# A change to a kernel

A Trainium2 kernel in raw Bass. Each change is traced through the code before it is run; then its result is given, and at the end why.

## The inputs

From the reference program:

~~~python
D_MODEL = 1024
BATCH = 1
SEQ = 512
DEPTH = 1
GRID_W = 64
CTX_LEN = 256
D_MIX = D_MODEL
HEAD_DIM = 64
RW_W = D_MIX // 4
RW_H = RW_W // HEAD_DIM
RW_DH = HEAD_DIM
RW_LW = 64
RW_LA = 64
RW_LG = 128
NA_W = D_MIX // 2
NA_H = NA_W // HEAD_DIM
NA_KR = 8
NA_KC = 16
SC_W = D_MIX - RW_W - NA_W
SC_K = 3
PEER_H = 8
PEER_NKEYS = 128
PEER_N = PEER_NKEYS * PEER_NKEYS
PEER_DQ = 256
PEER_TOPK = 16
PEER_CHUNK = 128
NORM_EPS = 1e-6
GN_EPS = 64e-5
NEG_INF = -1e30
IN_SPLITS = (RW_W, RW_W, RW_W, 2 * RW_LW, 2 * RW_LA, RW_LG, NA_W, NA_W, NA_W, SC_W, SC_W, SC_W)
D_IN = sum(IN_SPLITS)
DEPTH_2 = 2
MEM_LEN = 256
ROPE_THETA = 10000.0
BLOCK = 128
SWA_HEADS = 8
SWA_KV_HEADS = 2
SWA_WINDOW = 128
MLA_HEADS = 8
MLA_Q_RANK = 384
MLA_KV_RANK = 256
MLA_NOPE_DIM = 64
MLA_ROPE_DIM = 32
MLA_V_DIM = 64
A_Q = SWA_HEADS * HEAD_DIM
A_KV = SWA_KV_HEADS * HEAD_DIM
EVEN_IN = A_Q + 2 * A_KV + MLA_Q_RANK + MLA_KV_RANK + MLA_ROPE_DIM
DIL_HEADS = D_MODEL // HEAD_DIM
X_HEADS = 4
def setup_inputs(seed=0):
    out = dict(first_inputs(seed))
    for name, value in second_inputs(seed + 1).items():
        if name != "x":
            out[name + "_2"] = value
    return out
def setup_inputs(seed=0):
    import zlib
    import numpy as np
    out = dict(_drawn_inputs(seed))
    spreads = {}
    factors = {'norm1_g': 6.08,
     'norm2_g': 8.0,
     'rw_w_up': 8.0,
     'rw_a0': 8.0,
     'rw_a_up': 2.726,
     'rw_k_k': 8.0,
     'rw_k_a': 8.0,
     'rw_lnx_g': 8.0,
     'na_rpb': 8.0,
     'l0_mix_norm_2': 8.0,
     'l0_sinks_2': 8.0,
     'l0_q_norm_2': 8.0,
     'l0_kv_norm_2': 8.0,
     'l0_x_norm_2': 8.0,
     'l0_mem_norm_2': 8.0,
     'l0_ffn_norm_2': 6.38,
     'l1_mix_norm_2': 8.0,
     'l1_x_norm_2': 8.0,
     'l1_mem_norm_2': 8.0,
     'l1_ffn_norm_2': 19.692,
     'final_norm_2': 7.886}
    for name, (base, spread) in spreads.items():
        noise = np.random.default_rng([zlib.crc32(name.encode()), seed]).standard_normal(out[name].shape)
        drawn = base * np.exp(spread * noise) if base else spread * noise
        out[name] = jnp.asarray(drawn.astype(out[name].dtype))
    for name, factor in factors.items():
        out[name] = (out[name] * factor).astype(out[name].dtype)
    return out
~~~

## The kernel

This version passes the check below. Parts that the changes do not touch are left out, as marked.

~~~python
from contextlib import ExitStack
import numpy as np
import concourse.bass as bass
from concourse import mybir
F32 = mybir.dt.float32
U32 = mybir.dt.uint32
I32 = mybir.dt.int32
ACT = mybir.ActivationFunctionType
ALU = mybir.AluOpType
AX = mybir.AxisListType.X
P = 128
D = 1024
# ... lines 13 to 22 left out
    def __init__(self, sem, step=1):
        self.sem, self.step, self.value, self.at = sem, step, 0, {}
    def up(self, key):
        self.value += self.step
        assert self.at.setdefault(key, self.value) == self.value, key
        return self.sem, self.step
# ... lines 29 to 36 left out
    def wait_ge(self, signal, key):
        if not self.counting:
            v = signal.at[key]
            if self.met.get(signal, 0) < v:
                self.met[signal] = v
                self.e.wait_ge(signal.sem, v)
    def up(self, signal, key=None):
        self.steps += 1
        self.latest = signal, (self.steps if key is None else key)
        return signal.up(self.latest[1])
# ... lines 47 to 49 left out
    def claim(self, place, signal, key):
        if place in self.over:
            self.wait_ge(*self.over[place])
        self.over[place] = signal, key
# ... lines 54 to 71 left out
def columns(w, c0, n):
    return w.rearrange("(c p) n -> p c n", p=P)[:, :, c0:c0 + n]
# ... lines 74 to 76 left out
def constants():
# ... lines 78 to 98 left out
    c["cols"] = np.stack([np.tile(f64, 4), inv96, np.full(P, 1e-6), np.full(P, 64e-5),
# ... lines 100 to 109 left out
    c0 = np.clip(ci - 8, 0, 48)
    ok = ((cj >= c0) & (cj < c0 + 16))
# ... lines 112 to 148 left out
def memory(k, A, PS):
    C = k.C
    k.bank = [PS[:, 512 * b:512 * b + 512] for b in range(8)]
# ... lines 152 to 155 left out
    for name in ("ident", "ones", "headones", "flip", "rot64", "rot96", "cols"):
        k.K[name] = A.take(C[name].shape[1])
    k.ident, k.ones, k.headones = k.K["ident"], k.K["ones"], k.K["headones"]
    k.EPS = k.K["cols"][:, 2:3]
# ... lines 160 to 195 left out
def attention_memory(a, A, width):
    a.S = [A.take(width) for _ in range(2)]
    a.PT = [A.take(width) for _ in range(2)]
    a.O = [A.take(P) for _ in range(TT)]
# ... lines 200 to 238 left out
    S, na = k.S, k.na
# ... lines 240 to 245 left out
def prelude_sp(k, p):
    S, I, na = k.S, k.I, k.na
# ... lines 248 to 255 left out
    for name in ("ones", "cols", "headones", "flip", "rot64", "rot96"):
# ... lines 257 to 277 left out
    S = k.S
# ... lines 279 to 315 left out
def prelude_act(k, p):
    S = k.S
    for tag, dst, n in (("x", k.XT, T), ("ctx", k.HC, TC)):
        for c in range(0, DC, 2):
            p.wait_ge(S.transposes_filled, (tag, c))
            p.e.activation(dst[:, c, :], k.bank[c][:, 0:n], ACT.Copy).then_inc(*p.up(S.act_transposed, (tag, c)))
# ... lines 322 to 331 left out
    for j, (tag, r, n) in enumerate((("lat", k.rstd, T), ("ctx", k.rstd_ctx, TC))):
        p.wait_ge(S.norm_filled, tag)
        p.e.activation(r, k.bank[2 + j][:, 0:n], ACT.Sqrt, scale=1.0 / D, bias=k.EPS).then_inc(*p.up(S.norm_root, tag))
    for g in range(ADA):
        p.wait_ge(S.ada_filled, g)
        p.e.activation(k.ada_out[0:2, T * g:T * g + T], k.bank[4 + g % 2][0:2, :], ACT.Copy).then_inc(*p.up(S.ada_rows, g))
    p.wait_ge(S.gains_ready, 1)
    for j, (tag, x) in enumerate((("lat", k.HT), ("ctx", k.HC))):
        for c in range(0, DC, 2):
            p.wait_ge(S.normed, (tag, c))
            p.e.activation(x[:, c, :], x[:, c, :], ACT.Identity, bias=k.mod[:, c, j:j + 1],
                           scale=k.gains[j][:, c:c + 1]).then_inc(*p.up(S.act_scaled, (tag, c)))
def prelude_dve(k, p):
    S, na = k.S, k.na
# ... lines 346 to 353 left out
    for tag, src, dst, r in (("lat", k.XT, k.HT, k.rstd), ("ctx", k.HC, k.HC, k.rstd_ctx)):
        p.wait_ge(S.norm_root, tag)
        p.e.reciprocal(r, r).then_inc(*p.up(S.vector_step))
# ... lines 357 to 373 left out
    S, na = k.S, k.na
# ... lines 375 to 380 left out
    S = k.S
# ... lines 382 to 396 left out
    S = k.S
# ... lines 398 to 404 left out
    S = k.S
# ... lines 406 to 416 left out
def load_w(k, p, slot, pieces, key):
    p.claim(("w", slot), k.S.proj_filled, key)
    for j, (c0, w, n, src) in enumerate(pieces):
        p.e.dma_start(k.W[slot][:, 0:n, c0:c0 + w], src).then_inc(
# ... lines 421 to 431 left out
def attention_order(a):
# ... lines 433 to 436 left out
    for u in range(n):
# ... lines 438 to 440 left out
        elif u % 2 == 0:
# ... lines 442 to 446 left out
        if u:
            yield "output", u - 1
# ... lines 449 to 455 left out
    yield "output", n - 1
# ... lines 457 to 465 left out
    S, m = k.S, units[first][4].shape[1]
# ... lines 467 to 478 left out
def attention_pe(k, p, a):
    S = k.S
    run(a.prep_pe(k, p, a, 0))
    barrier(k, p, a.name + "<")
    for i in range(a.n):
        work = Work(a.prep_pe(k, p, a, i + 1) if i + 1 < a.n else None)
        units = a.units(i)
        for step, u in attention_order(a):
            key = a.name, i, u
            if step == "project":
                work.advance(u)
                continue
            if step == "rest":
                run(work.steps)
                continue
            if step == "next":
                work.to_qk()
                continue
            if step == "values":
                a.values_pe(k, p, a, i)
                continue
            tile, c0, w, qa, ka, va, bias, sink = units[u]
# ... lines 501 to 504 left out
            elif step == "weights":
# ... lines 506 to 514 left out
            elif step == "output":
                p.wait_ge((S.act_weights, S.dve_weights)[u % 2], key)
                p.wait_ge(S.values_ready, a.values_at(i))
                p.claim(("bank", a.out), S.output_scaled, key)
# ... lines 519 to 522 left out
                ins.then_inc(*p.up(S.output_filled, key))
            elif step == "store":
                p.wait_ge(S.output_scaled, key)
                p.claim(("bank", a.store), (S.act_stored, S.dve_stored)[tile % 2], key)
                p.e.transpose(k.bank[a.store][:, 0:P], a.O[tile], k.ident).then_inc(*p.up(S.store_filled, key))
    barrier(k, p, a.name + ">")
def attention_act(k, p, a):
    S = k.S
    run(a.prep_act(k, p, a, 0))
    barrier(k, p, a.name + "<")
    for i in range(a.n):
        work = Work(a.prep_act(k, p, a, i + 1) if i + 1 < a.n else None)
        units = a.units(i)
        for step, u in attention_order(a):
            key = a.name, i, u
            if step == "project":
                work.advance(u)
                continue
            if step == "rest":
                run(work.steps)
                continue
            if step == "next":
                work.to_qk()
                continue
            if step == "values":
                a.values_act(k, p, a, i)
                continue
            tile, c0, w, qa, ka, va, bias, sink = units[u]
            m, nb = ka.shape[1], 0 if bias is None else bias.shape[1]
            if step == "scores":
                group, s, cols = a.scores[u % len(a.scores)], a.S[u % 2], a.small[:, u % 4, :]
                low = cols[:, 0:1]
# ... lines 555 to 558 left out
                if nb:
                    last = nb == m and sink is None
                    p.e.activation(s[:, 0:nb], s[:, 0:nb], ACT.Exp, bias=low, scale=-1.0, accum_out=cols[:, 2:3]).then_inc(
                        *(p.up(S.weights_exp, key) if last else p.up(S.scalar_step)))
                if nb < m:
                    c = 3 if nb else 2
                    p.e.activation(s[:, nb:m], k.PS[:, group[0] * 512 + nb:group[0] * 512 + m], ACT.Exp, bias=low, scale=-1.0,
                                   accum_out=cols[:, c:c + 1]).then_inc(*p.up(S.weights_exp, key))
                if sink is not None:
                    p.e.activation(cols[:, 3:4], sink, ACT.Exp, bias=low, scale=-1.0).then_inc(*p.up(S.weights_exp, key))
            elif step == "weights" and u % 2 == 0:
                group = a.weights[u % len(a.weights)]
                old = before(a, i, u, 2)
                if old:
                    p.wait_ge(S.output_filled, old)
                p.wait_ge(S.weights_filled, key)
                p.e.activation(a.PT[0][:, 0:m], k.PS[:, group[0] * 512:group[0] * 512 + m],
                               ACT.Copy).then_inc(*p.up(S.act_weights, key))
            elif step == "store" and tile % 2 == 0:
                p.wait_ge(S.store_filled, key)
                p.e.activation(a.dst(i, tile), k.bank[a.store][:, 0:P], ACT.Copy).then_inc(*p.up(S.act_stored, key))
    barrier(k, p, a.name + ">")
def attention_dve(k, p, a):
    S = k.S
# ... lines 583 to 585 left out
    for i in range(a.n):
        work = Work(a.prep_dve(k, p, a, i + 1) if i + 1 < a.n else None)
        units = a.units(i)
        for step, u in attention_order(a):
            key = a.name, i, u
            if step == "project":
                work.advance(u)
                continue
            if step == "rest":
                run(work.steps)
                continue
            if step == "next":
# ... lines 598 to 601 left out
                continue
            if step == "values":
                continue
            tile, c0, w, qa, ka, va, bias, sink = units[u]
            m, nb = ka.shape[1], 0 if bias is None else bias.shape[1]
            cols = a.small[:, u % 4, :]
            low = cols[:, 0:1]
            if step == "scores":
# ... lines 610 to 616 left out
                if nb:
                    last = nb == m and sink is None
                    p.e.tensor_tensor_reduce(out=s[:, 0:nb], in0=ps[:, 0:nb], in1=bias, scale=1.0, scalar=FAR, op0=ALU.add,
                                             op1=ALU.min, accum_out=low).then_inc(
                                                 *p.up(S.scores_low if last else S.scores_biased, key))
                if nb < m:
                    c = 1 if nb else 0
                    p.e.tensor_reduce(cols[:, c:c + 1], ps[:, nb:m], AX, ALU.min).then_inc(
                        *(p.up(S.vector_step) if nb else p.up(S.scores_low, key)))
                    if nb:
                        p.in_order()
                        p.e.tensor_tensor(low, low, cols[:, 1:2], ALU.min).then_inc(*p.up(S.scores_low, key))
# ... lines 629 to 631 left out
            elif step == "weights" and u % 2 == 1:
                group = a.weights[u % len(a.weights)]
                old = before(a, i, u, 2)
                if old:
                    p.wait_ge(S.output_filled, old)
# ... lines 637 to 639 left out
            elif step == "output":
                p.wait_ge(S.weights_exp, key)
                if sink is not None or 0 < nb < m:
                    p.e.tensor_tensor(cols[:, 2:3], cols[:, 2:3], cols[:, 3:4], ALU.add).then_inc(*p.up(S.vector_step))
                p.in_order()
                p.e.reciprocal(cols[:, 4:5], cols[:, 2:3]).then_inc(*p.up(S.vector_step))
                p.in_order()
                if c0 == 0 and i:
                    p.wait_ge(S.store_filled, (a.name, i - 1, a.end_of(tile)))
                p.wait_ge(S.output_filled, key)
                p.e.tensor_scalar(a.O[tile][:, c0:c0 + w], k.bank[a.out][:, 0:w], cols[:, 4:5], None,
                                  ALU.mult).then_inc(*p.up(S.output_scaled, key))
            elif step == "store" and tile % 2 == 1:
                p.wait_ge(S.store_filled, key)
# ... lines 654 to 682 left out
def tokens_act(k, p, b, v_t, blocks, key):
    p.wait_ge(k.S.values_filled, key)
    p.e.activation(v_t, k.bank[b][:, 0:blocks * P].rearrange("p (k n) -> p k n", n=P),
                   ACT.Copy).then_inc(*p.up(k.S.values_ready, key))
def rotary_act(k, p, m, raw, b, scale, key, former=None, n=T):
# ... lines 688 to 690 left out
    p.e.activation(raw[0:m, :], k.bank[b][0:m, 0:n], ACT.Copy,
                   **({} if scale is None else dict(scale=scale))).then_inc(*p.up(k.S.raw_ready, key))
def rotary_pe(k, p, m, rot, raw, b, key, n=T):
# ... lines 694 to 697 left out
def rotary_dve(k, p, m, raw, parts, cos, sin, b, key, n=T):
# ... lines 699 to 704 left out
def na_bias_pe(k, p, i):
    S, na = k.S, k.na
    p.wait_ge(S.landed(f"bias{i}"), (2 * i + 1, 1))
    for h in (2 * i, 2 * i + 1):
        for j, (c0, m) in enumerate(NA_PARTS):
            p.claim(("bank", 7), S.bias_kept, (h, j))
            p.e.matmul(k.bank[7][:, 0:m * 64], k.K["flip"], na.bias[:, h, c0 * 64:(c0 + m) * 64], start=True, stop=True,
                       skip_group_check=True).then_inc(*p.up(S.bias_filled, (h, j)))
            yield
def na_bias_dve(k, p, i):
    S, na = k.S, k.na
    for h in (2 * i, 2 * i + 1):
        for j, (c0, m) in enumerate(NA_PARTS):
            yield
            part = na.bias[:, h, c0 * 64:(c0 + m) * 64].rearrange("p (a b) -> p a b", b=64)
# ... lines 720 to 734 left out
def na_prep_pe(k, p, a, i):
    S = k.S
    for j in range(3):
        p.wait_ge(S.landed(f"w{j}"), ("na", i))
        for part, (src, n) in enumerate(((k.HT, T), (k.HC, TC))[:2 if j else 1]):
            key = "na", i, j, part
            if i == 0 and j < 2 and part == j:
                tag = ("lat", "ctx")[part]
                p.wait_ge(S.act_scaled, (tag, DC - 2))
# ... lines 744 to 749 left out
def na_prep_act(k, p, a, i):
    S = k.S
    for j, dst in enumerate((a.q_n, a.k_n, a.v_f)):
        for part, (c0, n) in enumerate(((0, T), (T, TC))[:2 if j else 1]):
            key = "na", i, j, part
            yield from pauses(DC)
            if j % 2 == 0:
# ... lines 757 to 761 left out
                p.e.activation(dst[:, c0:c0 + n], k.bank[7][:, 0:n], ACT.Copy,
                               **(dict(scale=-0.125) if j == 0 else {})).then_inc(*p.up(S.act_emptied, key))
# ... lines 764 to 767 left out
def na_prep_dve(k, p, a, i):
    S = k.S
    for j in range(3):
        for part, (c0, n) in enumerate(((0, T), (T, TC))[:2 if j else 1]):
            key = "na", i, j, part
            yield from pauses(DC)
            if j == 1:
                p.in_order()
                p.wait_ge(S.proj_filled, key)
                p.e.tensor_copy(a.k_n[:, c0:c0 + n], k.bank[7][:, 0:n]).then_inc(*p.up(S.dve_emptied, key))
# ... lines 778 to 781 left out
    S = k.S
# ... lines 783 to 790 left out
def na_values_act(k, p, a, i):
    if i:
        p.wait_ge(k.S.output_filled, ("na", i - 1, 7))
# ... lines 794 to 806 left out
    S, rw = k.S, k.rw
# ... lines 808 to 843 left out
def z_act(k, p, beside):
    for n, (tag, i) in enumerate(Z_BLOCKS):
        w = TC if tag == "z_ctx" else T
        p.wait_ge(k.S.proj_filled, (tag, i))
        p.e.activation(z_place(k, tag, i), k.bank[n % 3][:, 0:w], ACT.Copy).then_inc(*p.up(k.S.act_emptied, (tag, i)))
# ... lines 849 to 911 left out
    S, rw, I = k.S, k.rw, k.I
# ... lines 913 to 920 left out
def rwkv_inputs_pe(k, p):
    S, rw = k.S, k.rw
    for _ in range(3):
        yield
    for g in range(2):
        p.wait_ge(S.keys_squared, g)
        for b, (c0, w) in enumerate(HALVES):
            p.claim(("bank", 3 + 2 * g + b), S.keys_root, g)
            ins = p.e.matmul(k.bank[3 + 2 * g + b][:, 0:w], k.headones, rw.sq[:, g, c0:c0 + w], start=True, stop=True,
# ... lines 930 to 935 left out
    for d in range(2):
        h = slice(64 * d, 64 * d + 64)
        for g in range(2):
            for x, up, src, done in ((3, rw.w_up, rw.Z[:, 6, :], S.decay_sigmoid), (5, rw.a_up, rw.Z[:, 7, :], S.rate_sigmoid)):
                for j, (c0, w) in enumerate(HALVES):
                    p.claim(("bank", x + j), done, (d, g))
                    ins = p.e.matmul(k.bank[x + j][:, 0:w], up[h, g * P:g * P + P], src[h, c0:c0 + w], start=True, stop=True,
# ... lines 943 to 962 left out
def rwkv_inputs_act(k, p):
    S, rw, cg = k.S, k.rw, k.cg
# ... lines 965 to 974 left out
    for g in range(2):
        at = 512 * (3 + 2 * g)
        p.wait_ge(S.keys_filled, g)
        p.e.activation(rw.sq[:, g, :], k.PS[:, at:at + TK], ACT.Sqrt, bias=k.K["cols"][:, 4:5]).then_inc(*p.up(S.keys_root, g))
# ... lines 979 to 981 left out
    for d in range(2):
        for g in range(2):
# ... lines 984 to 993 left out
            p.e.activation(rw.sq[:, 1, :], rw.sq[:, 0, :], ACT.Identity, scale=ka[:, g:g + 1],
# ... lines 995 to 1001 left out
    for g in range(2):
        p.wait_ge(S.head_filled, ("gate", g))
        p.e.activation(rw.gate[:, g, :], k.bank[3 + g], ACT.Copy).then_inc(*p.up(S.head_gated, g))
def rwkv_inputs_dve(k, p):
    S, rw, cg = k.S, k.rw, k.cg
# ... lines 1007 to 1014 left out
    for g in range(2):
        p.wait_ge(S.keys_root, g)
        p.e.reciprocal(rw.sq[:, g, :], rw.sq[:, g, :]).then_inc(*p.up(S.vector_step))
# ... lines 1018 to 1038 left out
    S, rw = k.S, k.rw
# ... lines 1040 to 1051 left out
    S, rw = k.S, k.rw
# ... lines 1053 to 1062 left out
    S = k.S
# ... lines 1064 to 1104 left out
    S, rw = k.S, k.rw
# ... lines 1106 to 1111 left out
    for step, (name, left, right, w) in enumerate((
            ("N", AB, lambda s: B.BB[:, s, :], P),
            ("M1", B.BB, lambda s: KR[:, s, 0:nk, :], 64 * nk),
            ("M2", B.KB, lambda s: KR[:, s, 0:nk, :], 64 * nk))):
        bank = chunk_bank(k, B, c, step)
# ... lines 1117 to 1122 left out
        bank = chunk_bank(k, B, c, step)
# ... lines 1124 to 1128 left out
        bank = chunk_bank(k, B, c, step)
# ... lines 1130 to 1160 left out
def chunk_inputs_act(k, p, c):
    S, rw = k.S, k.rw
# ... lines 1163 to 1168 left out
    p.e.activation(B.E2, decays(rw.Ls, c), ACT.Exp, scale=C0).then_inc(*p.up(S.decay_exp, (c, 2)))
# ... lines 1170 to 1172 left out
    p.e.activation(B.E1[x], decays_and_zero(rw.Ls, c), ACT.Exp, scale=-C0).then_inc(*p.up(S.decay_exp, (c, 1)))
# ... lines 1174 to 1177 left out
    for a, h in enumerate(HEAD):
        p.e.activation(B.AB[x][h, :, h], B.KR[x][h, :, 0, :], ACT.Copy).then_inc(
# ... lines 1180 to 1182 left out
    S, rw = k.S, k.rw
# ... lines 1184 to 1204 left out
    S, rw = k.S, k.rw
# ... lines 1206 to 1227 left out
def chunk_act(k, p, c):
    S, rw = k.S, k.rw
# ... lines 1230 to 1236 left out
    def copied(step, name, dst):
        p.wait_ge(S.chunk_filled, (c, name))
        p.e.activation(flat(dst), chunk_bank(k, B, c, step), ACT.Copy).then_inc(*p.up(S.chunk_copied, (c, name)))
    for _ in range(3):
        yield
    for step, name, dst in ((3, "Bt", B.Bt), (4, "T0", B.Tb), (5, "Kt", B.Kt), (6, "Vt", B.Vt)):
        copied(step, name, dst)
        yield
    for l in range(1, 5):
# ... lines 1246 to 1252 left out
        elif l == 1:
# ... lines 1254 to 1259 left out
    S, rw = k.S, k.rw
# ... lines 1261 to 1267 left out
    bank = chunk_bank(k, B, c, 0)
# ... lines 1269 to 1276 left out
    for step, name, mask, dst, rows in ((1, "M1", "m_bk", B.NT, B.M1R), (2, "M2", "m_kk", B.M2, B.M2R)):
# ... lines 1278 to 1307 left out
    S, rw = k.S, k.rw
# ... lines 1309 to 1339 left out
    S, rw = k.S, k.rw
# ... lines 1341 to 1366 left out
    S, rw = k.S, k.rw
# ... lines 1368 to 1378 left out
    S, rw = k.S, k.rw
# ... lines 1380 to 1400 left out
    S, rw = k.S, k.rw
# ... lines 1402 to 1410 left out
def chunks(k, p, part, state, outputs):
    k.rw.turn = 0
    for c in range(0, 12, 2):
# ... lines 1414 to 1416 left out
        if state is None:
            continue
# ... lines 1419 to 1427 left out
    S, rw = k.S, k.rw
# ... lines 1429 to 1435 left out
    S, rw = k.S, k.rw
# ... lines 1437 to 1440 left out
def heads_act(k, p):
    S, rw = k.S, k.rw
# ... lines 1443 to 1445 left out
    for h in range(2):
        p.wait_ge(S.head_filled, ("spread", h))
        p.e.activation(rw.o_ra[h], k.bank[6 + h], ACT.Sqrt, scale=1.0 / 64, bias=k.K["cols"][:, 3:4]).then_inc(
            *p.up(S.spread_root, h))
def heads_dve(k, p):
    S, rw, cg = k.S, k.rw, k.cg
# ... lines 1452 to 1457 left out
    for h in range(2):
        y, ra = rw.YT[:, :, half(h)], by_pair(rw.o_ra[h])
        p.wait_ge(S.spread_root, h)
        p.e.reciprocal(rw.o_ra[h], rw.o_ra[h]).then_inc(*p.up(S.vector_step))
# ... lines 1462 to 1482 left out
    S = k.S
# ... lines 1484 to 1495 left out
    S = k.S
# ... lines 1497 to 1508 left out
    S = k.S
# ... lines 1510 to 1516 left out
    S = k.S
# ... lines 1518 to 1521 left out
    S = k.S
# ... lines 1523 to 1527 left out
def norm2_root_act(k, p, h):
    S = k.S
    p.wait_ge(S.norm_filled, ("norm2", h))
    p.e.activation(k.rstd[:, half(h)], k.bank[7][:, 0:TH], ACT.Sqrt, scale=1.0 / D, bias=k.EPS).then_inc(
        *p.up(S.norm_root, ("norm2", h)))
def norm2_shift_act(k, p, h):
    S = k.S
    for c in range(DC):
        x = k.HT[:, c, half(h)]
        p.wait_ge(S.normed, (("norm2", h), c))
        p.e.activation(x, x, ACT.Identity, bias=k.mod[:, 24 + c, 0:1]).then_inc(*p.up(S.act_scaled, (("norm2", h), c)))
def norm2_inverse_dve(k, p, h):
    S = k.S
    r = k.rstd[:, half(h)]
    p.wait_ge(S.norm_root, ("norm2", h))
    p.e.reciprocal(r, r).then_inc(*p.up(S.vector_step))
def norm2_scale_dve(k, p, h):
    S = k.S
# ... lines 1546 to 1549 left out
def rows_pe(k, p, h):
    S = k.S
    p.wait_ge(S.act_scaled, (("norm2", h), DC - 1))
# ... lines 1553 to 1559 left out
def rows_act(k, p, h):
    S = k.S
    for t in range(2):
        for part in range(2):
            key = "peer", 2 * h + t, part
            p.wait_ge(S.transposes_filled, key)
            p.e.activation(k.peer.H2[:, 2 * h + t, T * part:T * part + T], k.bank[2 * t + part], ACT.Copy).then_inc(
# ... lines 1567 to 1657 left out
    S = k.S
# ... lines 1659 to 1684 left out
def scores_pe(k, p, q):
    S, e = k.S, k.peer
    h, t0, t1 = CHOICES[q]
    ws, ks, _, _ = choice_buffers(k, q)
    cols = slice(t0 * P, t1 * P)
    def query(j, cs):
# ... lines 1691 to 1693 left out
        for c in cs:
            if q == 0 and j == 0:
                p.wait_ge(S.act_scaled, (("norm2", 0), c))
            ins = p.e.matmul(k.bank[4][:, cols], ws[j][:, c, :], k.HT[:, c, cols], start=c == 0, stop=c == DC - 1, skip_group_check=True)
# ... lines 1698 to 1719 left out
def scores_act(k, p, q):
    S, e = k.S, k.peer
    h, t0, t1 = CHOICES[q]
    cols = slice(t0 * P, t1 * P)
    for j in range(2):
# ... lines 1725 to 1727 left out
        p.e.activation(e.Q[:, j, cols], k.bank[4][:, cols], ACT.Copy).then_inc(*p.up(S.query_ready, (q, j)))
        p.wait_ge(S.keys_turned, (q, j))
        p.e.activation(e.KTr[:, j, :], k.bank[6][:, 0:P], ACT.Copy).then_inc(*p.up(S.subkeys_ready, (q, j)))
# ... lines 1731 to 1734 left out
        p.e.activation(flat(e.SC[j])[:, cols], k.bank[5][:, cols], ACT.Copy).then_inc(*p.up(S.key_scores, (q, j)))
# ... lines 1736 to 1785 left out
    S = k.S
# ... lines 1787 to 1796 left out
def select_dve(k, p, q):
    S, e = k.S, k.peer
# ... lines 1799 to 1842 left out
    p.e.reciprocal(e.SUM[:, ts], e.SUM[:, ts]).then_inc(*p.up(S.vector_step))
# ... lines 1844 to 1860 left out
def peer_pool(k, p):
    S, e = k.S, k.peer
    tables = {"u": k.I["peer_u"][0], "v": k.I["peer_v"][0]}
    for slot, key in gathers():
# ... lines 1865 to 1868 left out
        elif j in on_pe(t):
# ... lines 1870 to 1888 left out
def peer_steps(k, p, window, beside, second):
    work = table = block = None
    for n, (combine, dots) in enumerate(peer_units()):
# ... lines 1892 to 1896 left out
        elif combine and combine[1] >= 2 and block is None:
# ... lines 1898 to 1913 left out
    S, e = k.S, k.peer
# ... lines 1915 to 1926 left out
                        p.claim(("bank", b), S.tile_added, (t, half))
# ... lines 1928 to 1932 left out
def peer_act(k, p):
    S, e = k.S, k.peer
    old, x = {}, 0
    first_scores_act(k, p)
    for n, combine, dots, between in peer_steps(k, p, window_act, beside_act, second_act):
        for j in range(KN):
            if combine and j in on_pe(combine[1]):
# ... lines 1940 to 1944 left out
                p.e.activation(e.diag[x % 4], k.ident, ACT.Copy, scale=e.AV[:, (n - 1) % 2, j:j + 1]).then_inc(
# ... lines 1946 to 1952 left out
def peer_dve(k, p):
    S, e = k.S, k.peer
# ... lines 1955 to 1957 left out
    for n, combine, dots, between in peer_steps(k, p, window_dve, beside_dve, second_dve):
        for j in range(KN):
# ... lines 1960 to 1971 left out
            if dots:
# ... lines 1973 to 1981 left out
                p.e.tensor_tensor_reduce(out=e.prod, in0=e.ring[slot], in1=e.H2[:, t, :], scale=1.0, scalar=0.0, op0=ALU.mult,
# ... lines 1983 to 2001 left out
def second_memory(k, A):
# ... lines 2003 to 2026 left out
    for h, a in enumerate(k.half):
# ... lines 2028 to 2051 left out
        a.O = [k.K["headones"], k.K["flip"]]
# ... lines 2053 to 2059 left out
        a.h_id = h
# ... lines 2061 to 2066 left out
    S = k.S
# ... lines 2068 to 2096 left out
def beside_pe(k, p, h):
    S = k.S
# ... lines 2099 to 2118 left out
    if h in (4, 6):
        l = (h - 4) // 2
        p.wait_ge(S.mem_normed, (l, DC - 1))
        for j in range(8):
# ... lines 2123 to 2126 left out
            for x in range(2):
# ... lines 2128 to 2133 left out
                elif j >= 4:
# ... lines 2135 to 2141 left out
def beside_act(k, p, h):
    S = k.S
# ... lines 2144 to 2150 left out
    if h in (1, 2):
        for half in range(2):
# ... lines 2153 to 2155 left out
            p.e.activation(k.MT[:, 4 * half:4 * half + 4, P * (h - 1):P * h], k.bank[7].rearrange("p (a b) -> p a b", b=P),
                           ACT.Copy).then_inc(*p.up(S.mem_turned, (h - 1, half)))
    if h == 3:
# ... lines 2159 to 2163 left out
        p.e.activation(k.mem_r, k.bank[7][:, 0:TC], ACT.Sqrt, scale=1.0 / D, bias=k.EPS).then_inc(*p.up(S.norm_root, "mem"))
    if h in (4, 6):
        l = (h - 4) // 2
        for j in range(8):
# ... lines 2168 to 2170 left out
            if j < 4:
                p.e.activation(k.mem_k[l][:, j, :], k.bank[7][:, 0:TC], ACT.Copy).then_inc(*p.up(S.mem_ready, (l, j)))
            else:
                p.e.activation(k.mem_v[l][:, :, P * (j - 4):P * (j - 3)], k.bank[7][:, 0:TC].rearrange("p (a b) -> p a b", b=P),
                               ACT.Copy).then_inc(*p.up(S.mem_ready, (l, j)))
            yield
def beside_dve(k, p, h):
    S = k.S
    if h in (0, 1):
# ... lines 2180 to 2188 left out
        p.e.tensor_scalar(ang, ang, k.K["cols"][:, h:h + 1], None, ALU.mult).then_inc(*p.up(S.vector_step))
# ... lines 2190 to 2218 left out
    if h == 3:
# ... lines 2220 to 2222 left out
        p.e.reciprocal(k.mem_r, k.mem_r).then_inc(*p.up(S.vector_step))
# ... lines 2224 to 2234 left out
def occupied(k, p, a, n, b):
    if a.h_id == 0:
# ... lines 2237 to 2241 left out
def load_wide(k, p, key, pieces, over=None):
# ... lines 2243 to 2247 left out
def landed_wide(k, p, key, last=0):
# ... lines 2249 to 2251 left out
def by_columns(w, c0, n, chunks=DC):
    return lambda slot: [(slot.rearrange("p (c n) -> p c n", n=256)[:, 0:chunks, 0:n], columns(w, c0, n))]
# ... lines 2254 to 2266 left out
def early_product_pe(k, p, a, bank, w, norm, source, done):
    for x in range(2):
        yield from product_pe(k, p, bank[:, TH * x:TH * x + TH], lambda c: w[:, c, P * x:P * x + P], lambda c: a.u[:, c, :], DC,
                              (k.S.proj_filled, done) if x else None, norm, made=k.S.act_scaled)
# ... lines 2271 to 2281 left out
def square_act(k, p, a, tag, i, norm=None, gain=None):
    S = k.S
    p.wait_ge(S.residual_added, (tag, i))
    if a.late and norm is not None:
        for c in (2 * i, 2 * i + 1):
            p.e.activation(a.u[:, c, :], a.X[:, c, :], ACT.Copy, scale=k.cg[gain][:, c:c + 1]).then_inc(*p.up(S.act_scaled, (norm, c)))
    p.e.activation(pairs(squares_of(a, i, tag)), a.X[:, 2 * i:2 * i + 2, :], ACT.Square).then_inc(*p.up(S.residual_squared, (tag, i)))
def sum_dve(k, p, a, tag, i):
    S = k.S
# ... lines 2291 to 2299 left out
    S = k.S
# ... lines 2301 to 2309 left out
    S = k.S
# ... lines 2311 to 2323 left out
def scale_act(k, p, a, tag):
    yield 4 * MM
    p.wait_ge(k.S.norm_filled, tag)
    p.e.activation(a.r[:, 0, :], k.bank[3][:, 0:TH], ACT.Sqrt, scale=1.0 / D, bias=k.EPS).then_inc(*p.up(k.S.norm_root, tag))
    yield 2000
    yield 2000
def scale_dve(k, p, a, tag, dst, gain, then=None, needed=True):
    S = k.S
# ... lines 2332 to 2334 left out
    p.e.reciprocal(a.r[:, 0, :], a.r[:, 0, :]).then_inc(*p.up(S.vector_step))
# ... lines 2336 to 2345 left out
def out_pe(k, p, a, tag, stores, chunks=DC):
    S = k.S
    def block(c):
        for stored in stores[c]:
            p.wait_ge(*stored)
# ... lines 2351 to 2373 left out
def experts_pe(k, p, a, tag):
    S, e, h = k.S, k.peer, a.h_id
# ... lines 2376 to 2393 left out
    S = k.S
# ... lines 2395 to 2405 left out
class Unit:
    def __init__(self, tile, c0, w, q, keys, values, bias, sink, ready, values_at, ends, dst, block, mark=None):
        self.tile, self.c0, self.w, self.q, self.keys, self.values = tile, c0, w, q, keys, values
        self.bias, self.sink, self.ready, self.values_at, self.ends, self.dst = bias, sink, ready, values_at, ends, dst
# ... lines 2410 to 2412 left out
class Fill:
    def __init__(self, steps):
        self.steps, self.marks, self.held = steps, set(), None
    def take(self, n, unit):
        while n:
# ... lines 2418 to 2425 left out
            elif x[0] == "after":
# ... lines 2427 to 2435 left out
def unit_order(units):
# ... lines 2437 to 2439 left out
    for u in range(n):
# ... lines 2441 to 2449 left out
        yield "weights", u
        if u:
            yield "output", u - 1
            if units[u - 1].ends:
                ended.append(u - 1)
        yield "pause", u
    yield "rest", 0
    for x in ended:
        yield "store", x
    yield "output", n - 1
    yield "store", n - 1
def stores_of(k, a, name, units):
    out = {}
    for u, x in enumerate(units):
        if x.ends:
            out.setdefault(x.block, []).append((stored_by(k, a, x.tile), (name, u)))
    return out
def weights_by(k, a, u):
    return k.S.act_weights if a.h_id == 0 or u % 2 == 0 else k.S.dve_weights
def stored_by(k, a, tile):
    return k.S.act_stored if a.h_id == 0 or tile == 0 else k.S.dve_stored
def unit_cost(unit):
    return unit.m * 5 + 300
def both_halves(units, u):
    return (u + 1 < len(units) and units[u].c0 == 0 and units[u + 1].c0 == 64 and units[u].q.shape[0] == 64
            and units[u + 1].q.shape[0] == 64)
def unit_scores_pe(k, p, name, units, group):
    S = k.S
    for u in group:
        x = units[u]
        for ready in x.ready:
            p.wait_ge(*ready)
        if x.nb < x.m:
            p.claim(("bank", 2 + u % 2), S.weights_exp, (name, u))
        else:
            p.claim(("bank", 2 + u % 2), S.scores_low if x.sink is None else S.scores_biased, (name, u))
    for j in range(len(units[group[0]].keys)):
        for u in group:
            x, c0 = units[u], sum(y.shape[1] for y in units[u].keys[:j])
            ins = p.e.matmul(k.bank[2 + u % 2][:, c0:c0 + x.keys[j].shape[1]], x.q, x.keys[j], start=True, stop=True,
                             skip_group_check=True)
            if j == len(x.keys) - 1:
                ins.then_inc(*p.up(S.scores_filled, (name, u)))
def units_pe(k, p, a, name, units, fill, rate):
    S, filled, made = k.S, 0, set()
    for step, u in unit_order(units):
        x, key = units[u], (name, u)
# ... lines 2497 to 2501 left out
        elif step == "rest":
            yield from fill.rest()
        elif step == "pause":
            yield unit_cost(x)
        elif step == "scores":
            yield from fill.until(x.mark, u - 1)
            if u in made:
                continue
            group = (u, u + 1) if both_halves(units, u) else (u,)
            made.update(group)
            unit_scores_pe(k, p, name, units, group)
        elif step == "weights":
            if filled < 4 * MM:
                occupied(k, p, a, 1, 4)
            p.wait_ge(S.weights_exp, key)
            p.claim(("bank", 4), weights_by(k, a, u), key)
            for j in range(x.m // P):
                ins = p.e.transpose(k.bank[4][:, j * P:j * P + P], a.S[u % 2][:, j * P:j * P + P], k.ident)
            ins.then_inc(*p.up(S.weights_filled, key))
        elif step == "output":
            if filled < 4 * MM:
                occupied(k, p, a, 1, 5)
            p.wait_ge(weights_by(k, a, u), key)
            p.wait_ge(*x.values_at)
            p.claim(("bank", 5), S.output_scaled, key)
            for j, values in enumerate(x.values):
                ins = p.e.matmul(k.bank[5][:, 0:x.w], a.PT[u % 2][:, j * P:j * P + P], values, start=j == 0,
                                 stop=j == len(x.values) - 1, skip_group_check=True)
            ins.then_inc(*p.up(S.output_filled, key))
        elif step == "store":
            p.wait_ge(S.output_scaled, key)
# ... lines 2533 to 2539 stand in the diff
        low = cols[:, 0:1]
        if step == "fill":
            yield from fill.take(rate, min(u + 1, len(units) - 1))
        elif step == "rest":
            yield from fill.rest()
        elif step == "pause":
            yield unit_cost(x)
        elif step == "scores":
            yield from fill.until(x.mark, u - 1)
            s, bank = a.S[u % 2], k.bank[2 + u % 2]
            if x.nb < x.m and u >= 2:
                p.wait_ge(S.weights_filled, (name, u - 2))
            p.wait_ge(S.scores_low, key)
            if x.nb:
                last = x.nb == x.m and x.sink is None
                p.e.activation(s[:, 0:x.nb], s[:, 0:x.nb], ACT.Exp, bias=low, scale=-1.0, accum_out=cols[:, 2:3]).then_inc(
                    *(p.up(S.weights_exp, key) if last else p.up(S.scalar_step)))
            if x.nb < x.m:
                c = 3 if x.nb else 2
                p.e.activation(s[:, x.nb:x.m], bank[:, x.nb:x.m], ACT.Exp, bias=low, scale=-1.0,
                               accum_out=cols[:, c:c + 1]).then_inc(*p.up(S.weights_exp, key))
            if x.sink is not None:
                p.e.activation(cols[:, 3:4], x.sink, ACT.Exp, bias=low, scale=-1.0).then_inc(*p.up(S.weights_exp, key))
        elif step == "weights" and weights_by(k, a, u) is S.act_weights:
            if u >= 2:
# ... lines 2565 to 2570 stand in the diff
def units_dve(k, p, a, name, units, fill, rate):
    S, stored = k.S, {}
    for step, u in unit_order(units):
        x, key = units[u], (name, u)
        cols = a.small[:, u % 4, :]
        low = cols[:, 0:1]
        if step == "fill":
            yield from fill.take(rate, min(u + 1, len(units) - 1))
        elif step == "rest":
            yield from fill.rest()
        elif step == "pause":
            yield unit_cost(x)
        elif step == "scores":
            yield from fill.until(x.mark, u - 1)
            s, bank = a.S[u % 2], k.bank[2 + u % 2]
            if x.nb and u >= 2:
                p.wait_ge(S.weights_filled, (name, u - 2))
            p.in_order()
            p.wait_ge(S.scores_filled, key)
            if x.nb:
                last = x.nb == x.m and x.sink is None
                p.e.tensor_tensor_reduce(out=s[:, 0:x.nb], in0=bank[:, 0:x.nb], in1=x.bias, scale=1.0, scalar=FAR, op0=ALU.add,
                                         op1=ALU.min, accum_out=low).then_inc(*p.up(S.scores_low if last else S.scores_biased, key))
            if x.nb < x.m:
                c = 1 if x.nb else 0
                p.e.tensor_reduce(cols[:, c:c + 1], bank[:, x.nb:x.m], AX, ALU.min).then_inc(
                    *(p.up(S.vector_step) if x.nb else p.up(S.scores_low, key)))
                if x.nb:
                    p.in_order()
                    p.e.tensor_tensor(low, low, cols[:, 1:2], ALU.min).then_inc(*p.up(S.scores_low, key))
            if x.sink is not None:
                p.in_order()
                p.e.tensor_tensor(low, low, x.sink, ALU.min).then_inc(*p.up(S.scores_low, key))
        elif step == "weights" and weights_by(k, a, u) is S.dve_weights:
            if u >= 2:
                p.wait_ge(S.output_filled, (name, u - 2))
            p.wait_ge(S.weights_filled, key)
            p.e.tensor_copy(a.PT[1][:, 0:x.m], k.bank[4][:, 0:x.m]).then_inc(*p.up(S.dve_weights, key))
        elif step == "output":
            p.wait_ge(S.weights_exp, key)
# ... lines 2611 to 2616 stand in the diff
                p.wait_ge(S.store_filled, stored[x.tile])
            p.wait_ge(S.output_filled, key)
            p.e.tensor_scalar(a.O[x.tile][:, x.c0:x.c0 + x.w], k.bank[5][:, 0:x.w], cols[:, 4:5], None,
                              ALU.mult).then_inc(*p.up(S.output_scaled, key))
            if x.ends:
                stored[x.tile] = key
        elif step == "store" and stored_by(k, a, x.tile) is S.dve_stored:
            p.wait_ge(S.store_filled, key)
            p.e.tensor_copy(x.dst, k.bank[4][:, 0:P]).then_inc(*p.up(S.dve_stored, key))
def rotate_act(k, p, a, j, src, scale, key, rows=P, made=None):
    n = src.shape[1]
    p.wait_ge(made or k.S.proj_filled, key)
    p.e.activation(a.raw[0:rows, j, 0:n], src, ACT.Copy, **({} if scale is None else dict(scale=scale))).then_inc(
        *p.up(k.S.raw_ready, key))
def rotate_pe(k, p, a, j, out, rot, key, rows=P):
    n = out.shape[1]
    if key[0] == "in":
# ... lines 2634 to 2637 left out
def rotate_dve(k, p, a, j, out, dst, cos, sin, key, rows=P):
# ... lines 2639 to 2647 left out
def inputs_sp(k, p, a):
    w, h = k.I["l0_w_in_2"], a.h_id
# ... lines 2650 to 2659 left out
def inputs_pe(k, p, a):
    S, h = k.S, a.h_id
    norm = "l0_mix", h
    def two(bank, name, last=0):
# ... lines 2664 to 2701 left out
def inputs_act(k, p, a):
    S, h = k.S, a.h_id
# ... lines 2704 to 2712 left out
    p.e.activation(k.swa_v[:, 2 * h:2 * h + 2, :], k.bank[5][:, 0:TH].rearrange("p (a b) -> p a b", b=P),
                   ACT.Copy).then_inc(*p.up(S.values_ready, ("swa", h)))
# ... lines 2715 to 2721 left out
    p.e.activation(a.CQ[:, 0:2, :], pairs(k.bank[6]), ACT.Copy).then_inc(*p.up(S.act_emptied, ("in", h, "cq01")))
# ... lines 2723 to 2730 left out
    p.e.activation(k.CKV[:, 1, TH * h:TH * h + TH], k.bank[5][:, 0:TH], ACT.Copy).then_inc(*p.up(S.scalar_step))
# ... lines 2732 to 2736 left out
def inputs_dve(k, p, a):
    S, h = k.S, a.h_id
# ... lines 2739 to 2762 left out
def latent_sp(k, p, a):
    h = a.h_id
# ... lines 2765 to 2770 left out
def latent_pe(k, p, a):
    S, h = k.S, a.h_id
# ... lines 2773 to 2775 left out
    for j, (c0, c1) in enumerate(((0, 3), (3, 5))):
        for c in range(c0, c1):
            ins = p.e.matmul(k.bank[6][:, TH * j:TH * j + TH], k.ones, a.squares[:, c, :], start=c == c0, stop=c == c1 - 1,
# ... lines 2779 to 2822 left out
def latent_act(k, p, a):
    S, h = k.S, a.h_id
# ... lines 2825 to 2827 left out
    for j, width in enumerate((384, 256)):
        p.e.activation(a.r[:, j, :], k.bank[6][:, TH * j:TH * j + TH], ACT.Sqrt, scale=1.0 / width, bias=k.EPS).then_inc(
            *(p.up(S.norm_root, ("latent", h)) if j else p.up(S.scalar_step)))
    for t in range(2 * h + 2):
        yield 4 * MM
        p.wait_ge(S.proj_filled, ("latent_v", h, t))
        p.e.activation(a.mla_v[:, t, :], k.bank[6], ACT.Copy).then_inc(*p.up(S.act_emptied, ("latent_v", h, t)))
    for i in range(4):
# ... lines 2836 to 2843 left out
        for j in range(2):
# ... lines 2845 to 2851 left out
            if h:
                p.e.activation(a.mla_k[i % 2][0:64, j, :], k.bank[j][0:64], ACT.Copy).then_inc(
                    *p.up(S.act_emptied, ("latent_k", h, i, j)))
            elif j:
                p.e.activation(a.mla_k[i % 2][0:64], pairs(k.bank[0][0:64]), ACT.Copy).then_inc(
                    *p.up(S.act_emptied, ("latent_k", h, i, j)))
        yield "latent", h, i
def latent_last(a, i):
    return ("even", a.h_id), 16 + 4 * i + 3
def latent_dve(k, p, a):
    S, h = k.S, a.h_id
# ... lines 2863 to 2867 left out
    p.e.reciprocal(a.r, a.r).then_inc(*p.up(S.vector_step))
# ... lines 2869 to 2891 left out
def even_units(k, a):
    h, out = a.h_id, []
# ... lines 2894 to 2914 left out
def cross_sp(k, p, a, l):
    for j in range(2):
        load_wide(k, p, ("xq", l, a.h_id, j), by_columns(k.I[f"l{l}_w_xq_2"], 256 * j, 256))
def cross_pe(k, p, a, l, source):
    S, h = k.S, a.h_id
    norm = f"x_norm{l}", h
    for j in range(2):
        w = landed_wide(k, p, ("xq", l, h, j)).rearrange("p (c n) -> p c n", n=256)
        p.claim(("bank", 6 + j), S.cross_ready, ("cross", l, h, j))
        if a.late and j == 0:
            yield from early_product_pe(k, p, a, k.bank[6], w, norm, source, ("xq", l, h, 0))
            continue
        for x in range(2):
            yield from product_pe(k, p, k.bank[6 + j][:, TH * x:TH * x + TH], lambda c: w[:, c, P * x:P * x + P],
                                  lambda c: (a.u if a.late else a.h)[:, c, :], DC, (S.proj_filled, ("xq", l, h, j)) if x else None,
                                  norm, made=S.act_scaled if a.late else None)
def cross_act(k, p, a, l):
    S, h = k.S, a.h_id
    for j in range(2):
# ... lines 2934 to 2936 left out
        p.e.activation(a.q[:, 2 * j:2 * j + 2, :], pairs(k.bank[6 + j]), ACT.Copy, scale=-float(P ** -0.5)).then_inc(
            *p.up(S.cross_ready, ("cross", l, h, j)))
def cross_dve(k, p, a, l):
    for j in range(2):
        yield from inputs_pauses(2)
        if a.late:
            late_dve(k, p, a, ("xq", l, a.h_id, j), k.bank[6 + j])
def cross_units(k, a, l):
    return [Unit(t, 0, P, a.q[:, i, P * t:P * t + P], [k.mem_k[l][:, i, :]], [k.mem_v[l][:, j, P * i:P * i + P] for j in range(2)],
                 None, None, [(k.S.cross_ready, ("cross", l, a.h_id, i // 2))], (k.S.mem_ready, (l, 7)), True,
                 a.o[:, i, P * t:P * t + P], i) for i in range(4) for t in range(2)]
def ffn_sp(k, p, a, l):
    I, h = k.I, a.h_id
# ... lines 2950 to 2957 left out
def ffn_pe(k, p, a, l):
    S, h = k.S, a.h_id
    tag, norm = ("ffn", l, h), (f"ffn_norm{l}", h)
    for i in range(NH // 2 + 1):
        if i < NH // 2:
            for b, name, emptied in ((2, "gate", S.gate_silu), (3, "up", S.hidden_ready)):
                w = landed_wide(k, p, (name, l, h, i)).rearrange("p (c n) -> p c n", n=256)
                p.claim(("bank", b), emptied, (l, h, i))
                if a.late and i == 0 and name == "gate":
                    yield from early_product_pe(k, p, a, k.bank[b], w, norm, ("xo", l, h), (name, l, h, i))
                    continue
# ... lines 2969 to 2971 left out
        if i == 0:
            continue
# ... lines 2974 to 2977 left out
        for n, (r, o) in enumerate(order):
# ... lines 2979 to 2985 left out
            elif not last and r and o == DC - 1:
# ... lines 2987 to 2989 left out
def ffn_act(k, p, a, l):
    S, h = k.S, a.h_id
# ... lines 2992 to 3006 left out
def ffn_dve(k, p, a, l):
    S, h = k.S, a.h_id
# ... lines 3009 to 3029 left out
def dilated_sp(k, p, a):
    w, h = k.I["l1_w_qkv_2"], a.h_id
# ... lines 3032 to 3034 left out
def dilated_pe(k, p, a):
    S, h = k.S, a.h_id
# ... lines 3037 to 3040 left out
    for i in range(4):
        if i >= 2:
            yield "after", 8 * (i - 2) + 7
        for b, name in ((6, "q"), (0, "k")):
            w = landed_wide(k, p, ("dil", h, name, i)).rearrange("p (c n) -> p c n", n=256)
            p.claim(("bank", b), S.raw_ready, ("dil", h, name, i))
            if a.late and i == 0 and name == "q":
                yield from early_product_pe(k, p, a, k.bank[b], w, norm, ("ffn", 0, h), ("dil", h, name, i))
                continue
# ... lines 3050 to 3062 left out
def dilated_act(k, p, a):
    S, h = k.S, a.h_id
    for i in range(4):
# ... lines 3066 to 3076 left out
        p.e.activation(a.dil_v[:, :, 256 * i:256 * i + 256], pairs(k.bank[1]), ACT.Copy).then_inc(*p.up(S.values_ready, ("dil", h, i)))
        yield 2 * MM
        yield "dil", h, i
def dilated_dve(k, p, a):
    S, h = k.S, a.h_id
# ... lines 3082 to 3096 left out
def dilated_units(k, a):
    h, out = a.h_id, []
# ... lines 3099 to 3114 left out
def result_sp(k, p, a):
    S, h = k.S, a.h_id
# ... lines 3117 to 3123 left out
def result_pe(k, p, a):
    S, h = k.S, a.h_id
# ... lines 3126 to 3133 left out
def result_act(k, p, a):
    h = a.h_id
    for t in range(2):
        p.wait_ge(k.S.transposes_filled, ("out", h, t, 0))
        p.e.activation(a.rows_out[:, t, 0:T], k.bank[result_bank(h, t, 0)], ACT.Copy).then_inc(*p.up(k.S.act_transposed, ("out", h, t)))
def result_dve(k, p, a):
    h = a.h_id
# ... lines 3141 to 3144 left out
def out_root_act(k, p, a, b, j):
    tag = "out_norm", a.h_id
    p.wait_ge(k.S.norm_filled, tag)
    p.e.activation(a.r[:, j, :], k.bank[b][:, 0:TH], ACT.Sqrt, scale=1.0 / D, bias=k.EPS).then_inc(*p.up(k.S.norm_root, tag))
def out_inverse_dve(k, p, a, j):
    p.wait_ge(k.S.norm_root, ("out_norm", a.h_id))
    p.in_order()
    p.e.reciprocal(a.r[:, j, :], a.r[:, j, :]).then_inc(*p.up(k.S.vector_step))
def out_scale_dve(k, p, a, j, cs):
    for c in cs:
        p.in_order()
        p.e.scalar_tensor_tensor(out=a.X[:, c, :], in0=a.X[:, c, :], scalar=k.cg["final_norm_2"][:, c:c + 1], in1=a.r[:, j, :],
                                 op0=ALU.mult, op1=ALU.mult).then_inc(*p.up(k.S.normed, (("out_norm", a.h_id), c)))
# ... lines 3158 to 3279 left out
    S = k.S
# ... lines 3281 to 3327 left out
        k.I, k.C, k.out, k.S = I, C, out, Signals(nc, ctx)
# ... lines 3329 to 3374 left out
~~~

## The check

Each version is built for the chip and then run in the instruction-level simulator with its race detector on. The run must end, and the outputs must be finite and agree with the reference within bounds. A version can fail by a data race, a semaphore race, a deadlock, NaN or inf, wrong values, a read of memory that it has not written, or a refusal by the build. The simulator fills memory that was never written with NaN and refuses most reads of bytes that still belong to an earlier tile. The race detector takes semaphore waits and drains, with what follows from them, as order. Queue order serves between TensorE's matmuls and transposes, except in the row-tile case below; on another engine it does not order a compute instruction's write after an earlier compute instruction's read, whatever the distance. It also counts as data races, when nothing orders them, two engines on one PSUM bank and 32-partition quadrant, reads included; two matmuls from different row tiles of one tiling mode into one bank and quadrant; and two Pool instructions in which different Q7 cores both read or both write the same 16 partitions, the cores being counted from each operand's start partition. A wait on an engine's compute instruction covers its earlier compute instructions. Most reads of SBUF or PSUM bytes last written under another tensor's name are refused, padding included.

## Change 1, to the kernel above

~~~diff
--- before.py
+++ after.py
@@ -2533,7 +2533,7 @@
             p.claim(("bank", 4), stored_by(k, a, x.tile), key)
             p.e.transpose(k.bank[4][:, 0:P], a.O[x.tile], k.ident).then_inc(*p.up(S.store_filled, key))
 def units_act(k, p, a, name, units, fill, rate):
-    S = k.S
+    S, stored = k.S, {}
     for step, u in unit_order(units):
         x, key = units[u], (name, u)
         cols = a.small[:, u % 4, :]
@@ -2565,6 +2565,15 @@
                 p.wait_ge(S.output_filled, (name, u - 2))
             p.wait_ge(S.weights_filled, key)
             p.e.activation(a.PT[u % 2][:, 0:x.m], k.bank[4][:, 0:x.m], ACT.Copy).then_inc(*p.up(S.act_weights, key))
+        elif step == "output" and a.h_id == 0:
+            if x.c0 == 0 and x.tile in stored:
+                p.wait_ge(S.store_filled, stored[x.tile])
+            p.wait_ge(S.vector_step, ("inverted", *key))
+            p.wait_ge(S.output_filled, key)
+            p.e.activation(a.O[x.tile][:, x.c0:x.c0 + x.w], k.bank[5][:, 0:x.w], ACT.Copy, scale=cols[:, 4:5]).then_inc(
+                *p.up(S.output_scaled, key))
+            if x.ends:
+                stored[x.tile] = key
         elif step == "store" and stored_by(k, a, x.tile) is S.act_stored:
             p.wait_ge(S.store_filled, key)
             p.e.activation(x.dst, k.bank[4][:, 0:P], ACT.Copy).then_inc(*p.up(S.act_stored, key))
@@ -2611,6 +2620,9 @@
             if x.sink is not None or 0 < x.nb < x.m:
                 p.e.tensor_tensor(cols[:, 2:3], cols[:, 2:3], cols[:, 3:4], ALU.add).then_inc(*p.up(S.vector_step))
             p.in_order()
+            if a.h_id == 0:
+                p.e.reciprocal(cols[:, 4:5], cols[:, 2:3]).then_inc(*p.up(S.vector_step, ("inverted", *key)))
+                continue
             p.e.reciprocal(cols[:, 4:5], cols[:, 2:3]).then_inc(*p.up(S.vector_step))
             p.in_order()
             if x.c0 == 0 and x.tile in stored:
~~~

### Trace

1. Hunks in order.
   - Hunk 1: `units_act` gains a dictionary `stored`.
   - Hunk 2: `units_act` gains an "output" branch for `a.h_id == 0`. It waits on `store_filled`, `vector_step` under key `("inverted", *key)`, and `output_filled`. It then writes `a.O[x.tile]` from PSUM bank 5 with `scale=cols[:, 4:5]` and increments `output_scaled`.
   - Hunk 3: in `units_dve`, half 0 gives its reciprocal the key `("inverted", *key)` on `vector_step` and leaves by `continue`. The `output_filled` wait, the `store_filled` wait, the `tensor_scalar` and its `output_scaled` increment are dropped there for half 0.

2. Operand legality of the new activation. The input is `k.bank[5][:, 0:x.w]` in PSUM, and the output `a.O` is an SBUF tile (`a.O = [k.K["headones"], k.K["flip"]]`). The scale is a `[P, 1]` column of `a.small`. The Trainium skill states that scale may be a `[128,1]` per-partition operand (ScalarE page) and that ScalarE reads PSUM (PSUM page). The operands are legal.

3. Is `cols[:, 4:5]` written before ACT reads it? DVE executes `reciprocal(cols[:, 4:5], cols[:, 2:3]).then_inc(*p.up(S.vector_step, ("inverted", *key)))`, and ACT waits on that same key. For ("even", 0), u = 0 the key is `("inverted", ("even", 0), 0)`. Every printed increment of `vector_step` is in DVE code, so its values follow one engine's order. The reciprocal itself still follows `p.wait_ge(S.weights_exp, key)` and `p.in_order()`. The read is ordered.

4. Can a later unit overwrite column 4 while ACT still reads it? Slots are `u % 4`, so unit 4 rewrites unit 0's slot. DVE reaches unit 4's reciprocal after waiting for `weights_exp` of unit 4. ACT issues that exponential after output 0, since `unit_order` yields `"output", u - 1` right after `"weights", u`. A wait on an engine's compute instruction covers its earlier compute instructions, so this reuse is closed by the `weights_exp` wait.

5. Are bank 5 and the O tile protected? PE has `p.claim(("bank", 5), S.output_scaled, key)` before the next output matmul, and `p.wait_ge(S.output_scaled, key)` before the store transpose. ACT itself carries the wait `p.wait_ge(S.store_filled, stored[x.tile])` before tile reuse. The pattern holds by key, provided that the number behind each `output_scaled` key is right.

6. Is that number right? The signal class has one semaphore and one counter per signal. `up` does `self.value += self.step`, then `assert self.at.setdefault(key, self.value) == self.value, key`. A wait uses `v = signal.at[key]` and emits `self.e.wait_ge(signal.sem, v)`. A key therefore means a position in the order in which `up` is traced, valid only if the increments happen at run time in that order.

7. Which engines now raise `output_scaled`? Before the change: `attention_dve` and `units_dve`, both DVE. After it: `attention_dve` for keys such as ("na", i, u) on DVE; `units_dve` with `h_id == 1` on DVE; the new branch with `h_id == 0` on ACT. Elsewhere the printed code keeps one engine per signal, for example `act_weights`/`dve_weights`, `act_stored`/`dve_stored` and `act_emptied`/`dve_emptied`. `output_scaled` loses that property, although its counter is still shared.

8. Numbers for the order of tracing. The driver that traces the programs is in the left-out lines. The printed functions are per engine (`units_pe(k, p, ...)`, `units_act`, `units_dve`), each with its own `p` and `self.counting`, so each engine's program is traced as one run. Let A be the number of half-0 outputs, N the neighbourhood outputs on DVE and B the half-1 outputs.
   - ACT traced first: half 0 takes 1..A, and ("na", 0, 0) becomes A + 1. At run time, the `attention_pe` line `p.claim(("bank", a.out), S.output_scaled, key)` makes the second output wait for A + 1. Only one DVE increment has happened. DVE's next `tensor_scalar` waits for the `output_filled` that PE has not issued, and ACT has not reached half 0. PE, DVE and ACT stand still.
   - DVE traced first: N takes 1..N, half 1 takes N + 1..N + B, and half 0 starts at N + B + 1. The first attention passes. In half 0, PE's second claim of bank 5 waits for N + B + 1 with N + 1 reached, plus whatever half 1 has added. For that wait to pass, all of half 1's outputs must be complete, its dilated layer included. PE's single queue is held at this claim and issues none of half 1's remaining matmuls. It hangs.

9. Could tracing phase by phase rescue it? If all engines are counted for the first attention and then for the second model, one engine's whole second-model run still precedes the other's. With ACT first, half 1's first output is numbered after every half-0 output of the even, cross and dilated layers. PE's claim after half 1's first output then needs every half-0 output, and hangs only if half-0 matmuls are later in PE's own queue. With DVE first the cycle of step 8 remains. Only a trace order equal to the run-time interleaving would give right values.

10. Does a race report come ahead of the hang? In both whole-engine orders of step 8, the stuck wait comes before any pair of ACT and DVE increments must mix: in the first attention only DVE has raised the semaphore, and with DVE first PE stalls at half 0's start. Mixing needs half 1 to have passed outputs of its own. A semaphore race is the second candidate.

11. Does dropping DVE's waits harm anything else? For half 0, DVE no longer waits for `output_filled`. Its later writes into `a.S` still have `p.wait_ge(S.weights_filled, (name, u - 2))`, and its score reads wait for `scores_filled`. DVE's output step no longer touches bank 5 in half 0. Nothing follows from that.

12. Weighing. Operands, column reuse and banks are sound when read by key. The decisive fault is the shared counter behind `output_scaled`, now raised from two instruction streams while each wait takes its number from tracing order. Under either engine-by-engine trace order, PE waits for a count that needs work behind that wait. The forecast is a deadlock on every schedule, with a semaphore race as the alternative if the unseen driver interleaves tracing.

Verdict before the run: it deadlocks (chance of passing: 4 in 100).

### Result

The version deadlocked.

~~~text
DeadlockException: Deadlock detected!
simulate(): machine quiescent with 29 timeline(s) still parked — deadlock:
  core 0 I-1099: parked on SemWait { wait: SyncWait { sync_type: semaphore, id: 128, ant_name: Some("dve_emptied"), wait_mode: sem_ge_imm, wait_value: Some(3), wait_reg: None }, receive_overhead_ns: 29 }
  core 0 I-11443: parked on SemWait { wait: SyncWait { sync_type: semaphore, id: 222, ant_name: Some("scores_low"), wait_mode: sem_ge_imm, wait_value: Some(4), wait_reg: None }, receive_overhead_ns: 8 }
  core 0 I-142: parked on SemWait { wait: SyncWait { sync_type: semaphore, id: 129, ant_name: Some("proj_filled"), wait_mode: sem_ge_imm, wait_value: Some(8), wait_reg: None }, receive_overhead_ns: 0 }
  core 0 I-14489: parked on SemWait { wait: SyncWait { sync_type: semaphore, id: 148, ant_name: Some("output_scaled"), wait_mode: sem_ge_imm, wait_value: Some(81), wait_reg: None }, receive_overhead_ns: 11 }
  core 0 I-22535: parked on SemWait { wait: SyncWait { sync_type: semaphore, id: 115, ant_name: Some("landed_ada00"), wait_mode: sem_ge_imm, wait_value: Some(80), wait_reg: None }, receive_overhead_ns: 35 }
[cut]
~~~

## Trying a fix

Step 8 found it, in its ACT-first case: I-14489 waits for `output_scaled` at 81, likely A = 80 half-0 outputs plus one. The repair must give ACT's outputs an ACT-raised counter; `scalar_step` is one at every printed place. Both PE uses in `units_pe` must follow.

~~~diff
--- before.py
+++ after.py
@@ -2467,4 +2467,6 @@
 def weights_by(k, a, u):
     return k.S.act_weights if a.h_id == 0 or u % 2 == 0 else k.S.dve_weights
+def scaled_by(k, a, key):
+    return (k.S.scalar_step, ("scaled", *key)) if a.h_id == 0 else (k.S.output_scaled, key)
 def stored_by(k, a, tile):
     return k.S.act_stored if a.h_id == 0 or tile == 0 else k.S.dve_stored
@@ -2524,5 +2526,5 @@
             p.wait_ge(weights_by(k, a, u), key)
             p.wait_ge(*x.values_at)
-            p.claim(("bank", 5), S.output_scaled, key)
+            p.claim(("bank", 5), *scaled_by(k, a, key))
             for j, values in enumerate(x.values):
                 ins = p.e.matmul(k.bank[5][:, 0:x.w], a.PT[u % 2][:, j * P:j * P + P], values, start=j == 0,
@@ -2530,5 +2532,5 @@
             ins.then_inc(*p.up(S.output_filled, key))
         elif step == "store":
-            p.wait_ge(S.output_scaled, key)
+            p.wait_ge(*scaled_by(k, a, key))
             p.claim(("bank", 4), stored_by(k, a, x.tile), key)
             p.e.transpose(k.bank[4][:, 0:P], a.O[x.tile], k.ident).then_inc(*p.up(S.store_filled, key))
@@ -2572,5 +2574,5 @@
             p.wait_ge(S.output_filled, key)
             p.e.activation(a.O[x.tile][:, x.c0:x.c0 + x.w], k.bank[5][:, 0:x.w], ACT.Copy, scale=cols[:, 4:5]).then_inc(
-                *p.up(S.output_scaled, key))
+                *p.up(*scaled_by(k, a, key)))
             if x.ends:
                 stored[x.tile] = key
~~~

Each counter now has one raising engine, so a key's number matches the run-time order, and PE waits for the right ACT output. No semaphore is added. The main risk is a left-out line that looks up a half-0 key on `output_scaled`, which would fail while building. A smaller one is a left-out DVE write that relied on the dropped `output_filled` wait. The printed waits on columns, bank 5 and the O tiles hold, so a pass is likely. Chance of passing: 80 in 100.

The patched version passed the check.

The pass confirms that splitting the counter by engine removes the deadlock; the patched version was not run on a chip. It cures the fault: ACT still scales half 0's outputs, and the waits stay at the same places in the source. It gives up nothing of the change. The four edits were not tested apart. That ACT alone raises `scalar_step` holds at the printed places and is a guess for left-out ones, and so is the total of 80.

## Why change 1 failed

The rule comes from the code: `up` numbers a key by the order in which the engine programs are traced, so the number holds only if the increments arrive in that order. Before the change every printed increment of `output_scaled` was DVE's, and one queue kept that order. A chip would hang too, since the unreachable number is built into the program.

The trace in hindsight. The forecast was right. Steps 6 to 8 decided it: one counter, two engines, numbers fixed by tracing. The result supports step 8's first case, with ACT's half-0 outputs numbered before the neighbourhood ones. The DVE-first case and step 9's phase-by-phase case were not run. Step 8 is likely wrong on where the first case stops. It names PE's second claim and a missing `output_filled`, but the parked waits for `dve_emptied` and `scores_low` suggest DVE held at its own `p.in_order()` after its first output, on the signal and key that `up` recorded in `self.latest`. The body of `in_order` is left out, so this is not certain. Step 8 said that the driver is in left-out lines. The semaphore race of step 10 did not come first; in the patched version the printed increments of `output_scaled` are DVE's alone, so it does not have that fault.

To carry over. When a change moves an instruction to another engine but keeps its semaphore, check whether that semaphore's wait numbers are counted in tracing order. If they are, a second engine raising it can make an earlier wait ask for increments that lie behind it.
